# Transformer block with adaptive norm, latent attention and product-key expert layer

A Trainium2 kernel in Tile, and a series of changes to it. Each change is traced through the code, then its result is given.

The kernel traces one block for 512 tokens in four blocks of 128: modulated input projections, a pooling branch, six-head causal attention, an output projection with layer norm, and a product-key expert layer. Many matmuls on pe take operands split by act and dve or pool into high and low parts, and SBUF tiles come from tags with fixed slot counts, such as 33 for S2 and 17 for F. PSUM is divided into three mm, two tp, one ms and two A banks during the attention part. The attention loop staggers scores, normalisation, transposes and value products over units u, and the generators mg and mixes advance beside it. In the expert layer, blocks 0 to 2 are summed densely in PSUM, while block 3 gathers its rows by index in the generator sparse; the framework orders conflicting accesses by the order of the code.

## The inputs

The reference program's inputs, by name, type and shape:

~~~text
x: float32 [1, 512, 1024]
c: float32 [1, 1024]
positions: int32 [1, 512]
w_ada: float32 [1, 1024, 6144]
b_ada: float32 [1, 6144]
w_in: float32 [1, 1024, 960]
pool_w: float32 [1, 4, 64, 64]
pool_scale: float32 [1, 256]
q_norm_g: float32 [1, 384]
w_uq: float32 [1, 384, 1152]
kv_norm_g: float32 [1, 256]
w_ukv: float32 [1, 256, 1536]
w_out: float32 [1, 1024, 1024]
ln1_g: float32 [1, 1024]
ln1_b: float32 [1, 1024]
w_peer_q: float32 [1, 1024, 2048]
peer_keys: float32 [1, 8, 2, 128, 128]
peer_u: float32 [1, 16384, 1024]
peer_v: float32 [1, 16384, 1024]
ln2_g: float32 [1, 1024]
ln2_b: float32 [1, 1024]
~~~

## The kernel

This version passes the check below. Parts that the changes do not touch are left out, as marked.

~~~python
import math
from contextlib import ExitStack
import numpy as np
import concourse.bass as bass
import concourse.tile as tile
from concourse import mybir
from concourse._compat import with_exitstack
F32 = mybir.dt.float32
F32R = mybir.dt.float32r
BF = mybir.dt.bfloat16
I32 = mybir.dt.int32
U32 = mybir.dt.uint32
AF = mybir.ActivationFunctionType
ALU = mybir.AluOpType
AX = mybir.AxisListType
PSUM = bass.MemoryType.PSUM
DRAM = bass.MemoryType.DRAM
P = 128
D = 1024
S = 512
NT = S // P
KD = D // P
D_POOL = 256
Q_LORA = 384
KV_LORA = 256
NH = 6
NOPE = 128
ROPE = 64
PH = 8
NK = 128
NZ = 7
NTR = 2
TOPK = 16
ALPHA = 2.0 ** 0.25
LN_EPS = 1e-5
RMS_EPS = 1e-6
NEG = -1e30
C_ID, C_ONE, C_MASK, C_IOTA, C_INVC, C_COL = 0, 128, 256, 384, 512, 544
C_SEL = 560
C_N = 816
DT = 3
ND = DT * 128
TB = 16
R_TS = 0.12
R_G = (0.31, 0.31, 0.1)
N_RES = 4
N_BACK = 36
RAMP = 12
LAST = 6
LL = 3
N_F = 17
N_S2 = 33
SCF = 15
NPRE = 2
NTP = 0.42
GP = 2
NPRE2 = 8
def shape_consts():
# ... lines 59 to 73 left out
    c[:, C_COL + 4] = RMS_EPS
    c[:, C_COL + 5] = LN_EPS
    return c
def two_pi_pieces(n=5, bits=8):
    from fractions import Fraction
    r = Fraction(math.pi) * 2 + Fraction(2 * 1.2246467991473532e-16)
    out = []
    for _ in range(n):
        e = math.floor(math.log2(r))
        u = Fraction(2) ** (e - bits + 1)
        q = (r // u) * u
        out.append(float(q))
        r -= q
    return out
def layout(x, c, positions, w_ada, b_ada, w_in, pool_w, pool_scale, q_norm_g, w_uq,
           kv_norm_g, w_ukv, w_out, ln1_g, ln1_b, w_peer_q, peer_keys, peer_u, peer_v,
           ln2_g, ln2_b):
    A = {}
# ... lines 92 to 133 left out
def trace(ctx: ExitStack, tc: tile.TileContext, A, out):
# ... lines 135 to 137 left out
    cpool = ctx.enter_context(tc.tile_pool(name="cpool", bufs=1))
    psA = ctx.enter_context(tc.tile_pool(name="psA", bufs=2, space=PSUM))
    dram = ctx.enter_context(tc.tile_pool(name="dram", bufs=1, space=DRAM))
    stages = ctx.enter_context(ExitStack())
    def stage(name, space=None):
        kw = {"space": space} if space else {}
        st = stages.enter_context(ExitStack())
        return st, st.enter_context(tc.tile_pool(name=name, bufs=1, **kw))
# ... lines 146 to 149 left out
    BUFS = {"S2": N_S2, "F": N_F, "H": 4, "G": 2, "s": 8, "sm": 16, "sr": 1, "sa": 4}
    uid = [0]
    def T(tag, shape, dt=F32):
        uid[0] += 1
        return pools.get(tag, cpool).tile(list(shape), dt, name=f"{tag}_{uid[0]}", tag=tag, bufs=BUFS[tag])
    def row(dt=F32, n=S):
        return T("S2", [P, n], dt)
    def wide(dt=F32, shape=(P, D)):
        return T("F", shape, dt)
    def bank(tag="mm", bufs=3, shape=(P, S)):
        uid[0] += 1
        return psum.tile(list(shape), F32, name=f"ps_{uid[0]}", tag=tag, bufs=bufs)
    def a_bank():
        uid[0] += 1
        return psA.tile([P, S], F32, name=f"a_{uid[0]}", tag="A", bufs=2)
    def f(t):
        return t.bitcast(F32)
    def mm3(o, pairs, first=True, last=True):
        n = len(pairs)
        for i, (lh, ll, rh, rl) in enumerate(pairs):
            pe.matmul(o, lh, rh, start=first and i == 0, stop=False)
            pe.matmul(o, lh, rl, start=False, stop=False)
            pe.matmul(o, ll, rh, start=False, stop=last and i == n - 1)
    def low(lo, src, hi, eng=None):
        if eng is pool:
            pool.tensor_sub(lo, src, f(hi))
        else:
            dve.tensor_sub(lo, src, f(hi))
    def split(hi, lo, src, eng=None):
        act.activation(hi, src, AF.Copy)
        low(lo, src, hi, eng)
    jobs, live, ueng, lows = [], {}, [pool], []
    done = {"load": 0, "split": 0}
    def job(src, shape=(P, KD, P), eng=None, dst=None):
        jobs.append((src, shape, eng, dst))
        return len(jobs) - 1
    def load_to(i):
        while done["load"] < min(i, len(jobs)):
            n = done["load"]
            src, shape, _, _ = jobs[n]
            live[n] = wide(shape=shape)
            sync.dma_start(live[n], src)
            done["load"] += 1
    def split_to(i):
        while done["split"] < min(i, len(jobs)):
            n = done["split"]
            load_to(n + 1)
            _, shape, eng, dst = jobs[n]
            w = live.pop(n)
            if dst is None:
                hi, lo = live[n] = wide(F32R, shape), wide(F32R, shape)
                if eng == "u" and ueng[0] is dve:
                    act.activation(hi, w, AF.Copy)
                    lows.append((lo, w, hi))
                else:
                    split(hi, lo, w, ueng[n % len(ueng)] if eng == "u" else eng)
            else:
                dst(w)
            done["split"] += 1
    def low_now():
        while lows:
            low(*lows.pop(0))
    def weights(i, ahead=3):
        low_now()
        split_to(i + 1)
        load_to(i + 1 + ahead)
        split_to(i + 2)
        return live.pop(i)
    after, soon = [], []
    def flush():
        while after:
            after.pop(0)()
        while soon:
            after.append(soon.pop(0))
    cst = cpool.tile([P, C_N], F32, name="cst")
# ... lines 225 to 228 left out
    gc = cpool.tile([P, 23], F32, name="gc")
    ps_col, qg_col, kvg_col, l1g_col, l1b_col = gc[:, 0:2], gc[:, 2:5], gc[:, 5:7], gc[:, 7:15], gc[:, 15:23]
    cact = cpool.tile([P, 8], F32, name="cact")
    identb = cpool.tile([P, P], BF, name="identb")
    maskb = cpool.tile([P, P], BF, name="maskb")
    modc = cpool.tile([P, 4, 8], F32, name="modc")
    bcol = cpool.tile([P, 6 * KD], F32, name="bcol")
    sync.dma_start(cact, A["cc"])
    act.activation(cact, cact, AF.Silu)
    one = cpool.tile([P, 1], F32, name="one")
# ... lines 239 to 248 left out
    cz = cpool.tile([P, 2, KD, 32], F32, name="cz")
# ... lines 250 to 292 left out
    g2r = cpool.tile([P, D], F32, name="g2r")
    mods = {}
    wo = {}
    WO = (0, 1, 3, 2, 4, 5, 6, 7)
# ... lines 297 to 325 left out
    MAGIC = 12582912.0
    PI = 3.1415925
# ... lines 328 to 333 left out
    def load_mod(k):
        wa[k] = [wide(shape=(P, 4, 2, P)) for _ in range(2)]
        for b in range(2):
            sync.dma_start(wa[k][b], A["wada1"][k][:, 4 * b:4 * b + 4])
        xT[k] = row()
        sync.dma_start(xT[k], A["xT"][:, k])
        load_to(jz[k] + 1)
# ... lines 341 to 357 left out
    def mod_cols(k):
        acc = sums.pop(k)
        cols[k] = bank("tp", 2)
        for i in range(2):
            for b, a in enumerate(acc):
                pe.matmul(cols[k][:, i:i + 1], a[:, i], one, start=b == 0, stop=b == len(acc) - 1)
    def mod_h(k):
        p = cols.pop(k)
        s, b = modc[:, 0, k:k + 1], modc[:, 1, k:k + 1]
        dve.scalar_tensor_tensor(s, p[:, 1:2], 1.0, bcol[:, KD + k:KD + k + 1], op0=ALU.add, op1=ALU.add)
        dve.tensor_add(b, p[:, 0:1], bcol[:, k:k + 1])
        act.activation(hTh[k], xT[k], AF.Identity, bias=b, scale=s)
        act.activation(xT[k], xT[k], AF.Identity, bias=b, scale=s)
    def win_hi(k):
        load_to(jz[k] + 1)
        done["split"] = jz[k] + 1
        win[k] = wide(F32R, (P, NZ * P)), wide(F32R, (P, NZ * P)), live.pop(jz[k])
        act.activation(win[k][0], win[k][2], AF.Copy)
    def win_low(k):
        h, l, w = win[k]
        low(l, w, h)
        win[k] = h, l
# ... lines 380 to 404 left out
    def col_sc2(x):
        dve.tensor_scalar(modc[:, 2], x, 1.0, None, op0=ALU.add)
    def col_sh2(x):
        dve.tensor_mul(modc[:, 3], l1b_col, modc[:, 2])
        dve.tensor_add(modc[:, 3], modc[:, 3], x)
        dve.tensor_mul(modc[:, 2], modc[:, 2], l1g_col)
    def mods_gen():
        yield from mod_pe(2 * D, "g1")
        yield from mod_pe(4 * D, col=col_sc2)
        yield from mod_pe(3 * D, col=col_sh2)
# ... lines 415 to 450 left out
    split_to(jzp + 1)
    def rsqrt(s, v, t):
        dve.reciprocal(s, s)
        dve.tensor_mul(t, s, s)
        dve.tensor_mul(t, t, v)
        dve.tensor_scalar(t, t, -0.5, 1.5, op0=ALU.mult, op1=ALU.add)
        dve.tensor_mul(s, s, t)
# ... lines 458 to 460 left out
    def z_lora(nm, j, n, gcol, p):
# ... lines 462 to 465 left out
        def then():
            m = bank("tp", 2) if nm == "q" else bank("ms", 1)
            for t in range(NT):
                for i in range(n):
                    pe.matmul(m[:, t:t + 1], ms[nm][i][:, t * P:(t + 1) * P], ones[:, 0:1], start=i == 0, stop=i == n - 1)
            st = T("s", [P, 24])
            v, s = st[:, 0:4], st[:, 4:8]
            dve.tensor_scalar(v, m[:, :NT], 1.0 / (n * P), RMS_EPS, op0=ALU.mult, op1=ALU.add)
            act.activation(s, v, AF.Sqrt)
            rsqrt(s, v, st[:, 8:12])
            d = row()
            for t in range(NT):
                dve.tensor_scalar(d[:, t * P:(t + 1) * P], ident, s[:, t:t + 1], None, op0=ALU.mult)
            def then2():
                m = bank("ms", 1)
                pe.matmul(m, ones, d, start=True, stop=True)
                for i in range(n):
                    dve.scalar_tensor_tensor(z[nm][i], z[nm][i], gcol[:, i:i + 1], m, op0=ALU.mult, op1=ALU.mult)
                    zhl[nm].append((row(F32R), row(F32R)))
                    act.activation(zhl[nm][i][0], z[nm][i], AF.Copy)
                for i in range(n):
                    low(zhl[nm][i][1], z[nm][i], zhl[nm][i][0])
            return then2
        return then
    krT = row()
    def z_kr(r):
        t = row()
        dve.tensor_copy(t[:64], r[64:])
        dve.tensor_mul(t[:64], t[:64], sinT[:64])
        dve.tensor_mul(krT[:64], r[:64], cosT[:64])
        dve.tensor_add(krT[:64], krT[:64], t[:64])
        dve.tensor_copy(krT[64:], krT[:64])
    ch, cl = [], []
    def z_pool(j, g):
        wa, wb = row(), row()
        prev = g
        for step in (1, 2, 4, 8)[:2 * j + 2]:
            lo = 64 if step == (2, 8)[j] else 0
            nxt = wa if step in (1, 4) else wb
            if lo:
                act.activation(nxt[:lo], prev[:lo], AF.Copy)
            act.activation(nxt[lo:, :step], prev[lo:, :step], AF.Copy)
            dve.tensor_add(nxt[lo:, step:], prev[lo:, step:], prev[lo:, :S - step])
            prev = nxt
        m = prev
        dve.tensor_mul(m[:, :16], m[:, :16], cst[:, C_INVC + 16 * j:C_INVC + 16 * j + 16])
        dve.tensor_scalar(m[:, 16:], m[:, 16:], ccol(2 + j), None, op0=ALU.mult)
        dve.tensor_sub(m, m, g)
        def then():
            p = bank()
            pe.matmul(p, poolw[:, j * P:(j + 1) * P], m, start=True, stop=True)
            ch.append(row(F32R))
            cl.append(row(F32R))
            act.activation(ch[j], p, AF.Copy, scale=ps_col[:, j:j + 1])
            dve.scalar_tensor_tensor(cl[j], p, ps_col[:, j:j + 1], f(ch[j]), op0=ALU.mult, op1=ALU.subtract)
        later.append(then)
    later = []
    poolw = row()
    pool.dma_start(poolw[:, :2 * P], A["poolw"])
    zr = {}
    def z_keep(i, p):
        zr[i] = row()
        act.activation(zr[i], p, AF.Copy)
    mg = mods_gen()
    for j in range(2):
        kv_stats = z_lora("kv", j, 2, kvg_col, zp[j])
    z_keep(0, zp[5])
    z_keep(2, zp[6])
    q_stats = z_lora("q", 0, 3, qg_col, zp[2])
    zp8 = bank("tp", 2)
    split_to(juk[0] + 1)
    wh, wl = live.pop(jzp)
    for k in range(KD):
        mm3(zp8, [(wh[:, k], wl[:, k], hTh[k], hTl[k])], first=k == 0, last=k == KD - 1)
        next(mg)
        for _ in range(NTR):
            next(tables, None)
        if k == 3:
            kv_norm = kv_stats()
# ... lines 545 to 547 left out
    for _ in range(4):
        next(mg)
    kv_norm()
    q_norm = q_stats()
    for _ in tables:
        pass
    kT, qT, uqw = [], {}, [None]
    kv, q3 = zhl["kv"], zhl["q"]
    for m in range(2):
        wh, wl = weights(juk[m])
        for h in range(3):
            p = bank()
            mm3(p, [(wh[:, h, k], wl[:, h, k], *kv[k]) for k in range(2)])
            if h == 2 and m == 0:
                q_norm()
            next(mg, None)
            kT.append(row())
            act.activation(kT[-1], p, AF.Copy)
    act.activation(sinT, sinT, AF.Sin, scale=ccol(1))
    act.activation(cosT, cosT, AF.Sin)
    z_kr(zr[2])
    vR = T("G", [P, NT, NH * P])
    for n in range(2):
        wh, wl = weights(juv[n])
        for t in range(NT):
            p = bank()[:, :384]
            ts = slice(t * P, t * P + P)
            mm3(p, [(kv[k][0][:, ts], kv[k][1][:, ts], wh[:, k], wl[:, k]) for k in range(2)])
            act.activation(vR[:, t, n * 384:(n + 1) * 384], p, AF.Copy)
            flush()
            next(mg, None)
    def uq(m):
        if m % 2 == 0:
            uqw[0] = weights(juq[m // 2])
        wh, wl = uqw[0]
        p = bank()
        mm3(p, [(wh[:, m % 2, k], wl[:, m % 2, k], *q3[k]) for k in range(3)])
        if m >= 9:
            t = row()
            dve.tensor_mul(t, p, sinT)
            dve.tensor_add(qT[m - 3], qT[m - 3], t)
            return
        qT[m] = row()
        act.activation(qT[m], p, AF.Copy)
        if m >= 6:
            pool.tensor_mul(qT[m], qT[m], cosT)
    for m in (6, 7, 8, 9, 10, 11, 0, 1):
        uq(m)
        next(mg, None)
        if m in (6, 8):
            z_pool(m // 2 - 3, zr[m // 2 - 3])
    for t in later:
        t()
    scale = (NOPE + ROPE) ** -0.5
    units = [(h, i) for h in range(0, NH, 2) for i in range(NT)]
    PR = {}
    pTs = T("G", [P, 2, 10, P])
    def att_s(h, i):
        n = (i + 1) * P
        ps = [bank(), bank()]
        qs = slice(i * P, n)
        for d, p in enumerate(ps):
            pe.matmul(p[:, :n], qT[h + d][:, qs], kT[h + d][:, :n], start=True, stop=False)
        for d, p in enumerate(ps):
            pe.matmul(p[:, :n], qT[6 + h // 2][64 * d:64 * d + 64, qs], krT[64 * d:64 * d + 64, :n], start=False, stop=False)
        for d, p in enumerate(ps):
            pe.matmul(p[:, i * P:n], identb, maskb, start=False, stop=True)
        for d, p in enumerate(ps):
            st = T("s", [P, 4])
            dve.reduce_max(st[:, 0:1], p[:, :n], axis=AX.X)
            dve.tensor_scalar(st[:, 1:2], st[:, 0:1], -scale, None, op0=ALU.mult)
            e = row()
            act.activation(e[:, :n], p[:, :n], AF.Exp, bias=st[:, 1:2], scale=scale, accum_out=st[:, 2:3])
            PR[h + d, i] = e, st
    def att_n(h, i):
        e, st = PR[h, i]
        n = (i + 1) * P
        dve.reciprocal(st[:, 3:4], st[:, 2:3])
        dve.tensor_scalar(e[:, :n], e[:, :n], st[:, 3:4], None, op0=ALU.mult)
    def att_t(h, i):
        tp = bank("tp", 2, (P, NT, P))
        e, _ = PR.pop((h, i))
        for k in range(i + 1):
            pe.transpose(tp[:, k], e[:, k * P:(k + 1) * P], ident)
        o = i * (i + 1) // 2
        act.activation(pTs[:, h % 2, o:o + i + 1], tp[:, :i + 1], AF.Copy)
    def att_v(h):
        o = bank("ms", 1)
        for i in range(NT):
            for k in range(i + 1):
                pe.matmul(o[:, i * P:(i + 1) * P], vR[:, k, h * P:(h + 1) * P], pTs[:, h % 2, i * (i + 1) // 2 + k],
                          start=k == 0, stop=k == i)
        ch.append(row(F32R))
        cl.append(row(F32R))
        act.activation(ch[2 + h], o, AF.Copy)
        dve.tensor_sub(cl[2 + h], o, f(ch[2 + h]))
    def ln_stats(b, st):
        mv, s, v, t = st[:, 12:14], st[:, 14:15], st[:, 15:16], st[:, 16:17]
        dve.bn_aggr(mv, st[:, 0:12])
        dve.tensor_scalar(v, mv[:, 1:2], LN_EPS, None, op0=ALU.add)
        act.activation(s, v, AF.Sqrt)
        rsqrt(s, v, t)
        return mv[:, 0:1], s
    def layer_norm(x2):
        st = T("s", [P, 24])
        b = st[:, 0:12].rearrange("p (a c) -> p a c", a=2)
        for n in range(2):
            dve.bn_stats(b[:, n], x2[:, n * S:(n + 1) * S])
        m, s = ln_stats(b, st)
        dve.tensor_scalar(x2, x2, m, s, op0=ALU.subtract, op1=ALU.mult)
    def mix(t, inside, res):
        xr = wide()
        sync.dma_start(xr, A["xr"][t * P:(t + 1) * P])
        x2 = wide()
        ts = slice(t * P, t * P + P)
        ps = [bank(), bank()] if t % 2 else [a_bank(), a_bank()]
        for i, c in enumerate(WO):
            for n in range(2):
                mm3(ps[n], [(ch[c][:, ts], cl[c][:, ts], *wo[c, n])], first=i == 0, last=i == KD - 1)
            if i == 5:
                inside()
            yield
        for n in range(2):
            ns = slice(n * S, n * S + S)
            dve.tensor_mul(x2[:, ns], ps[n], mods["g1"][:, ns])
            dve.scalar_tensor_tensor(x2[:, ns], xr[:, ns], ALPHA, x2[:, ns], op0=ALU.mult, op1=ALU.add)
        layer_norm(x2)
        res.append(x2)
    xn = []
    mixes = {0: mix(0, lambda: None, xn)}
    for u in range(len(units) + 3):
        if u < len(units):
            att_s(*units[u])
        for d in range(2):
            if 1 <= u <= len(units):
                h, i = units[u - 1]
                att_n(h + d, i)
        for d in range(2):
            if u >= 3 and units[u - 3][1] == NT - 1:
                att_v(units[u - 3][0] + d)
            if 2 <= u < len(units) + 2:
                h, i = units[u - 2]
                att_t(h + d, i)
            if u > len(units) + d:
                next(mixes[0])
            next(mg, None)
            flush()
        if u in (0, 4):
            for m in range(2):
                uq(u // 2 + 2 + m)
        if u in (6, 7, 9, 10):
            split_to(jwo[(6, 7, 9, 10).index(u)] + 1)
    split_to(jwo[7] + 1)
    for _ in mg:
        pass
    hh_t = [T("H", [P, 4, S], F32R) for _ in range(2)]
    hl_t = [T("H", [P, 4, S], F32R) for _ in range(2)]
    h2h = [hh_t[k // 4][:, k % 4] for k in range(KD)]
    h2l = [hl_t[k // 4][:, k % 4] for k in range(KD)]
    x1d = [dram.tile([P, D], F32, name=f"x1d{t}") for t in range(NT)]
    h2r = {}
    def transpose_h2(t, xn):
        ts = slice(t * P, t * P + P)
        full = wide(shape=(P, KD, P))
        for q in range(2):
            tp = bank("tp", 2, (P, 4, P))
            for k in range(4):
                pe.transpose(tp[:, k], xn[:, (4 * q + k) * P:(4 * q + k + 1) * P], ident)
            for k in range(4):
                kk = 4 * q + k
                a, b = modc[:, 2, kk:kk + 1], modc[:, 3, kk:kk + 1]
                act.activation(full[:, kk], tp[:, k], AF.Identity, bias=b, scale=a)
            dve.tensor_copy(hh_t[q][:, :, ts], full[:, 4 * q:4 * q + 4])
            dve.tensor_sub(hl_t[q][:, :, ts], full[:, 4 * q:4 * q + 4], f(hh_t[q][:, :, ts]))
        if t >= DT:
            h2r[t] = wide()
            for q in range(2):
                tp = bank("tp", 2, (P, 4, P))
                for k in range(4):
                    pe.transpose(tp[:, k], full[:, 4 * q + k], ident)
                act.activation(h2r[t][:, q * S:(q + 1) * S], tp.rearrange("p a b -> p (a b)"), AF.Copy)
    back, bf = {}, [None]
    NBF = 6
# ... lines 731 to 746 left out
        def gelu():
            if i >= NBF:
                back[i] = T("B", [P, ND])
            else:
                if i % 2 == 0:
                    bf[0] = wide()
                back[i] = bf[0][:, i % 2 * ND:(i % 2 + 1) * ND]
            act.activation(back[i], p, AF.Gelu)
        gelus.append(gelu)
    upart = [iter(())]
    def u_part():
        if next(upart[0], 0) == 0:
            upart[0] = u_parts()
            next(upart[0], 0)
    def u_step():
        for _ in upart[0]:
            pass
        n = nu[0]
        for _ in u_parts():
            pass
        return nu[0] > n
# ... lines 768 to 807 left out
    def top16(sets):
        for vals, idx, src in sets:
            dve.max(vals[:, 0:8], src)
        for vals, idx, src in sets:
            dve.max_index(idx[:, 0:8], vals[:, 0:8], src)
        for vals, idx, src in sets:
            dve.match_replace(src, vals[:, 0:8], src, NEG)
        for vals, idx, src in sets:
            dve.max(vals[:, 8:16], src)
        for vals, idx, src in sets:
            dve.max_index(idx[:, 8:16], vals[:, 8:16], src)
# ... lines 819 to 827 left out
        def then():
            p = bank("tp", 2, (P, NT, NK))
            for t in range(NT):
                pe.matmul(p[:, t], q[:, t * P:(t + 1) * P], key, start=True, stop=True)
            sc.append(row() if m < SCF else wide()[:, :S])
            sc[m] = sc[m].rearrange("p (t i) -> p t i", t=NT)
            act.activation(sc[m], p, AF.Copy)
        after.append(then)
    def top_first(m):
        top16([(v16[t][:, m // 2, m % 2], i16[t][:, m // 2, m % 2], sc[m][:, t]) for t in range(NT)])
    def pair_sums(h, eng):
        cands[h] = (row() if h < 7 else wide())[:, :NT * 64].rearrange("p (t c) -> p t c", t=NT)
        for t in range(0, NT, 2):
            for o, a0, na, nb in ((0, 0, 1, 16), (16, 1, 3, 8), (40, 4, 4, 4), (56, 8, 8, 1)):
                v = vis[t // 2][:, 0, :, h]
                dst = cands[h][:, t:t + 2, o:o + na * nb]
                s1, s2 = v[:, :, 0, a0:a0 + na], v[:, :, 1, 0:nb]
                if na > 1 and nb > 1:
                    dst = dst.rearrange("p t (a b) -> p t a b", a=na)
                    s1, s2 = s1.unsqueeze(3), s2.unsqueeze(2)
                eng.tensor_add(dst, s1.to_broadcast(dst.shape), s2.to_broadcast(dst.shape))
    def top_pairs(h):
        cd = cands.pop(h)
        top16([(sv16[t][:, h], pos16[t][:, h], cd[:, t]) for t in range(NT)])
    g2 = mod_pe(5 * D, "g2", dst=g2r)
    for m in range(16):
        peer_scores(m)
        next(g2, None)
        if m:
            top_first(m - 1)
            if m % 2 == 0:
                pair_sums(m // 2 - 1, pool)
            elif m > 1:
                top_pairs(m // 2 - 1)
    u_step()
    flush()
    u_step()
    top_first(15)
    pair_sums(7, dve)
    top_pairs(7)
    sb_front.close()
    ps_front.close()
    sb_main, main = stage("sb_main")
    pools["B"] = main
    sb_top, pools["sm"] = stage("sb_top")
    pools["sm2"] = pools["gp3"] = pools["bt"] = pools["sm"]
    ps_g, psg = stage("ps_g", PSUM)
    BUFS.update(B=N_BACK, W=4, sm2=2, gp3=2, bt=2, Y=1)
    sel = {}
    def top_second(t):
        H = PH
        sv, pos = sv16[t], pos16[t]
        g = T("sm", [P, H, TOPK])
        dve.tensor_sub(g, sv, sv[:, :, 0:1].to_broadcast([P, H, TOPK]))
        yield 0.17
        act.activation(g, g, AF.Exp)
        j, a, b, u = (T("sm", [P, H, TOPK]) for _ in range(4))
        dve.tensor_copy(j, pos)
        yield 0.17
        dve.tensor_scalar(a, j, 0.125, -1.4375, op0=ALU.mult, op1=ALU.add)
        yield 0.17
        dve.tensor_scalar(a, a, MAGIC, -MAGIC, op0=ALU.add, op1=ALU.add)
        yield 0.17
        dve.tensor_scalar(u, j, 0.25, -6.375, op0=ALU.mult, op1=ALU.add)
        yield 0.17
        dve.tensor_scalar(u, u, MAGIC, -MAGIC, op0=ALU.add, op1=ALU.add)
        yield 0.17
        dve.scalar_tensor_tensor(a, a, 0.0, u, op0=ALU.max, op1=ALU.max)
        yield 0.17
        dve.scalar_tensor_tensor(a, j, -48.0, a, op0=ALU.add, op1=ALU.max)
        yield 0.17
        dve.tensor_scalar(u, a, 8.0, 8.0, op0=ALU.mult, op1=ALU.add)
        yield 0.17
        dve.tensor_scalar(b, a, 4.0, 24.0, op0=ALU.mult, op1=ALU.add)
        yield 0.17
        dve.tensor_tensor(u, u, b, op=ALU.min)
        yield 0.17
        dve.scalar_tensor_tensor(u, a, 48.0, u, op0=ALU.add, op1=ALU.min)
        yield 0.17
        dve.tensor_scalar(b, a, 0.0, 8.0, op0=ALU.is_equal, op1=ALU.mult)
# ... lines 908 to 927 left out
        for n in range(3):
# ... lines 929 to 932 left out
            yield 0.17
        d = T("sm", [P, 2, 8, H], BF)
        dve.tensor_sub(d, ib[:, :, 8:], ib[:, :, :8])
        yield 0.17
        v = T("F", [P, 2, 8, TOPK * H], BF)
        for s in range(2):
            vs = v[:, s].rearrange("p e (k h) -> p e k h", h=H)
# ... lines 940 to 944 left out
        for n, e in ((1, 4), (2, 2), (3, 1)):
# ... lines 946 to 950 left out
            if e > 1:
                dve.tensor_add(lo, lo, hi)
                yield 0.1 + e / 8
        res = T("sm", [P, TOPK * H]), T("sm", [P, TOPK * H])
        for s in range(2):
            dve.tensor_add(res[s], v[:, s, 0], v[:, s, 1])
            yield 0.2
        sel[t] = res[0], res[1], gate
    iotab = cpool.tile([P, P], BF, name="iotab")
    dve.tensor_copy(iotab, iota)
    NQ = P // 4
    Gd = dram.tile([P, ND // TB, NK, TB], F32, name="Gd")
    def g_prep(t):
        i1, i2, gate = sel.pop(t)
        iT, gT, gP = T("sm2", [P, NQ // 2, 2, 8, 2], BF), T("sm", [P, P]), T("gp3", [P, NQ // 2, 3, 8, 2], BF)
        eight = lambda x: x.rearrange("p (q j) -> p q j", j=8)
        twice = lambda x: eight(x).unsqueeze(3).to_broadcast([P, NQ // 2, 8, 2])
        for x, y in ((gate, None), (i2, iT[:, :, 0]), (i1, iT[:, :, 1])):
            uid[0] += 1
            p = psg.tile([P, S], F32, name=f"tr_{uid[0]}", tag="tr", bufs=2)[:, :P]
            pe.transpose(p, x, ident)
            if y is None:
                act.activation(gT, p, AF.Copy)
            else:
                act.activation(y, twice(p), AF.Copy)
        for n in range(3):
            dve.tensor_copy(gP[:, :, n], twice(gT))
            if n < 2:
                dve.tensor_sub(eight(gT), eight(gT), gP[:, :, n, :, 0])
        return iT, gP
    def pairs(x, n):
        return x.rearrange("p a j d -> p (a j) d").unsqueeze(2).to_broadcast([P, n, P // 2, 2])
    def g_tiles():
        PB, L = TB // 4, LL
        oo, pp, parts, stg = {}, {}, {0: g_prep(0)}, None
        rows = lambda x: x.rearrange("p a j (i d) -> p (a j) i d", d=2)
        iota16 = iotab.rearrange("p (i d) -> p i d", d=2).unsqueeze(1).to_broadcast([P, 16, P // 2, 2])
        for q in range(DT * NQ + L + 1):
            t, i = divmod(q, NQ)
            if q % 2 == 0 and 2 <= q <= DT * NQ:
                o1, g = oo[q - 2], parts[(q - 2) // NQ][1][:, (q - 2) % NQ // 2]
                one = o1[0][:, 1:2].rearrange("p a j i -> p a (j i)").to_broadcast([P, 2, 8 * P])
                o1.append(wide(BF, (P, 2, 8, P)))
                dve.tensor_mul(rows(o1[1]), one, pairs(g[:, 1:], 16))
            if q % 2 == 0 and t < DT:
                oo[q] = [wide(BF, (P, 2, 8, P))]
                dve.tensor_tensor(rows(oo[q][0]), iota16, pairs(parts[t][0][:, i // 2], 16), op=ALU.is_equal)
            if q % 2 == 0 and 2 <= q <= DT * NQ:
                dve.tensor_mul(rows(o1[0][:, 1:2]), rows(o1[0][:, 1:2]), pairs(g[:, :1], 8))
            if L <= q < DT * NQ + L:
                j0 = (q - L) % 2 * 4
                ones2, rest = oo.pop(q - L) if j0 else oo[q - L]
                if not j0:
                    oo[q - L + 1] = oo.pop(q - L)
                uid[0] += 1
                p = pp[q - L] = psg.tile([P, 4, P], F32, name=f"gp_{uid[0]}", tag="gp", bufs=4)
                for j in range(4):
                    for n, x in enumerate((rest[:, 0], rest[:, 1], ones2[:, 1])):
                        pe.matmul(p[:, j], ones2[:, 0, j0 + j], x[:, j0 + j], start=n == 0, stop=n == 2)
            if q > L:
                r = q - L - 1
                if r % PB == 0:
                    stg = T("G", [P, NK, TB])
                act.activation(stg[:, :, r % PB * 4:r % PB * 4 + 4], pp.pop(r).rearrange("p t i -> p i t"), AF.Copy)
                if r % PB == PB - 1:
                    sync.dma_start(Gd[:, r // PB], stg)
            if t + 1 < DT:
                if i == 0:
                    nxt, spent = top_second(t + 1), 0.0
                while spent < NTP * i:
                    spent += next(nxt, 99.0)
                if i == NQ - 5 - GP:
                    for _ in nxt:
                        pass
                if i == NQ - 1 - GP:
                    parts[t + 1] = g_prep(t + 1)
            yield KD * R_G[min(t, DT - 1)]
    Gt, GG = {}, 8
    cnt, ns = [0.0], [0]
    def beside(gen, rate):
        for w in gen:
            cnt[0] += rate * KD + (w or 0)
            while cnt[0] >= 1.0:
                cnt[0] -= 1.0
                u_part()
    for _ in range(NPRE):
        u_step()
    ueng[:] = [dve]
    first = [top_second(DT), top_second(0)]
    def both():
        for _ in first[0]:
            next(first[1], None)
            yield 0
    beside(both(), R_TS)
    i1, i2, gate3 = sel.pop(DT)
    ci = T("sm", [P, P])
    dve.scalar_tensor_tensor(ci, i1, 128.0, i2, op0=ALU.mult, op1=ALU.add)
    cidx = cpool.tile([P, P], I32, name="cidx")
    dve.tensor_copy(cidx, ci)
    g3 = cpool.tile([P, P], F32, name="g3")
    dve.tensor_copy(g3, gate3)
    aT = cpool.tile([P, P], F32, name="a3")
    AHEAD = 3
    def gather(table, k):
        g = wide()
        pool.indirect_dma_start(out=g, out_offset=None, in_=table, in_offset=bass.IndirectOffsetOnAxis(ap=cidx[:, k:k + 1], axis=0))
        return g
    def late_rows():
        l1 = [wide() for _ in range(2)]
        for j in range(2):
            pool.dma_start(l1[j], A["lnr"][j:j + 1].to_broadcast([P, D]))
            yield
        for t in range(2, NT):
            x = wide()
            pool.dma_start(x, x1d[t])
            for _ in range(4):
                yield
            pool.tensor_mul(x, x, l1[0])
            for _ in range(3):
                yield
            pool.tensor_add(x, x, l1[1])
            pool.dma_start(x1d[t], x)
            yield
    def sparse():
        q = [gather(A["u"], k) for k in range(AHEAD - 1)]
        for k in range(P):
            if k + AHEAD <= P:
                q.append(gather(A["u"], k + AHEAD - 1))
            g = q.pop(0)
            dve.scalar_tensor_tensor(g, g, 1.0, h2r[DT], op0=ALU.mult, op1=ALU.mult, accum_out=aT[:, k:k + 1])
            yield
        act.activation(aT, aT, AF.Gelu)
        q = [gather(A["v"], k) for k in range(AHEAD - 1)]
        dve.tensor_mul(aT, aT, g3)
        y3 = T("Y", [P, D])
        extra = late_rows()
        for k in range(P):
            if k >= P // 2:
                next(extra, None)
            if k + AHEAD <= P:
                q.append(gather(A["v"], k + AHEAD - 1))
            g = q.pop(0)
            if k == 0:
                dve.tensor_scalar(y3, g, aT[:, 0:1], None, op0=ALU.mult)
            else:
                dve.scalar_tensor_tensor(y3, g, aT[:, k:k + 1], y3, op0=ALU.mult, op1=ALU.add)
            yield
        load_ln2([DT])
        yield
        finish(DT, [y3[:, n * S:(n + 1) * S] for n in range(2)], pool, True)
    side = sparse()
    for _ in first[1]:
        pass
    for _ in range(NPRE2):
        u_part()
    beside(g_tiles(), 0)
    for _ in range(N_RES):
        u_step()
    ps_g.close()
    sb_top.close()
    sb_w, pools["W"] = stage("sb_w")
    pools["Y"] = pools["W"]
    ps_acc, psacc = stage("ps_acc", PSUM)
    accs = [[psacc.tile([P, S], F32, name=f"acc{t}{n}") for n in range(2)] for t in range(DT)]
    V, Vhl, W = {}, {}, {}
    VL = 2
    def v_load(j):
        if j < NK:
            V[j] = wide()
            sync.dma_start(V[j], A["v"][j * P:(j + 1) * P])
    def g_load(g):
        if g * GG < NK:
            Gt[g] = T("G", [P, ND // TB, GG, TB])
            sync.dma_start(Gt[g], Gd[:, :, g * GG:(g + 1) * GG])
    def v_prep(j):
        if j < NK:
# ... lines 1127 to 1129 left out
            W[j] = T(tag, [P, ND], F32R), T(tag, [P, ND], F32R)
            Vhl[j] = wide(F32R), wide(F32R)
            act.activation(Vhl[j][0], v, AF.Copy)
            dve.tensor_mul(w3, w3, Gt[j // GG][:, :, j % GG])
            act.activation(W[j][0], w, AF.Copy)
            low(Vhl[j][1], v, Vhl[j][0])
            low(W[j][1], w, W[j][0])
            used[0] = j + 1
    def v_mm(t, n, js):
        ts, ns = slice(t * P, t * P + P), slice(n * S, n * S + S)
        mm3(accs[t][n], [(W[j][0][:, ts], W[j][1][:, ts], Vhl[j][0][:, ns], Vhl[j][1][:, ns]) for j in js],
            first=js[0] == 0, last=js[-1] == NK - 1)
    ln2, x1s = [], {}
    def load_ln2(ts):
        if not ln2:
            for j in range(2):
                ln2.append(wide())
                sync.dma_start(ln2[j], A["lnr"][2 + j:3 + j].to_broadcast([P, D]))
        x = T("G", [P, len(ts), D]) if len(ts) > 1 else wide(shape=(P, 1, D))
        for i, t in enumerate(ts):
            x1s[t] = x[:, i]
            sync.dma_start(x1s[t], x1d[t])
    def finish(t, acc, queue=sync, aside=False):
        x = x1s.pop(t)
        st = T("s", [P, 24])
        b = st[:, 0:12].rearrange("p (a c) -> p a c", a=2)
        halves = [slice(n * S, n * S + S) for n in range(2)]
        for n, ns in enumerate(halves):
            dve.tensor_mul(acc[n], acc[n], g2r[:, ns])
            dve.scalar_tensor_tensor(x[:, ns], x[:, ns], ALPHA, acc[n], op0=ALU.mult, op1=ALU.add)
            dve.bn_stats(b[:, n], x[:, ns])
        m, s = ln_stats(b, st)
        if aside:
            nm = st[:, 17:18]
            dve.scalar_tensor_tensor(nm, m, -1.0, s, op0=ALU.mult, op1=ALU.mult)
            act.activation(x, x, AF.Identity, bias=nm, scale=s)
            pool.tensor_mul(x, x, ln2[0])
            pool.tensor_add(x, x, ln2[1])
            queue.dma_start(out[t * P:(t + 1) * P], x)
            return
        for ns in halves:
            dve.scalar_tensor_tensor(x[:, ns], x[:, ns], m, ln2[0][:, ns], op0=ALU.subtract, op1=ALU.mult)
            dve.scalar_tensor_tensor(x[:, ns], x[:, ns], s, ln2[1][:, ns], op0=ALU.mult, op1=ALU.add)
            queue.dma_start(out[t * P:(t + 1) * P, ns], x[:, ns])
    NB = ND // TB - 1
    Gt[0] = T("G", [P, NB + 1, GG, TB])
    sync.dma_start(Gt[0][:, :NB], Gd[:, :NB, :GG])
    sync.dma_start(Gt[0][:, NB], Gd[:, NB, :GG])
    for j in range(VL):
        v_load(j)
    v_prep(0)
    nu0, ns0 = nu[0], ns[0]
    NJ = 2 * NK - nu0 - RAMP - 4
    np_, nl = [1], [VL]
    for j in range(NK):
# ... lines 1185 to 1187 left out
        if j == 2:
            g_load(1)
        while nu[0] < min(NK, nu0 - (nu0 - NK) * (j + 1) // (NK - 8)) and u_step():
            pass
        while np_[0] < j + 2 + (LAST - 1) * max(0, j + 1 + RAMP - NK) // (RAMP - LAST):
            v_prep(np_[0])
# ... lines 1194 to 1216 left out
def kernel(**inputs):
# ... lines 1218 to 1222 left out
    for name, a in arrays.items():
        aps[name] = nc.dram_tensor(f"in_{name}", a.shape, mybir.dt.from_np(a.dtype), kind="ExternalInput").ap()
    out = nc.dram_tensor("out_0", (S, D), F32, kind="ExternalOutput").ap()
# ... lines 1226 to 1230 left out
~~~

## The check

Each version is built for the chip and then run in the instruction-level simulator with its race detector on. The run must end, and the outputs must be finite and agree with the reference within bounds. A version can fail by a data race (a PSUM bank conflict among them), a semaphore race, a deadlock, NaN or inf, wrong values, a read of memory that it has not written, or a refusal by the build. The simulator fills memory that was never written with NaN and refuses most reads of bytes that still belong to an earlier tile. Tile gives a tile its slot at its first write; tiles of one tag take their slots in the order in which the code first writes them, while other ready work may be reordered; a deadlock over slots is found when the kernel is built.

## Change 1, to the kernel above

~~~diff
--- before.py
+++ after.py
@@ -599,26 +599,23 @@
     for t in later:
         t()
     scale = (NOPE + ROPE) ** -0.5
-    units = [(h, i) for h in range(0, NH, 2) for i in range(NT)]
+    units = [(h, i) for h in range(NH) for i in range(NT)]
     PR = {}
     pTs = T("G", [P, 2, 10, P])
     def att_s(h, i):
         n = (i + 1) * P
-        ps = [bank(), bank()]
+        p = bank()
         qs = slice(i * P, n)
-        for d, p in enumerate(ps):
-            pe.matmul(p[:, :n], qT[h + d][:, qs], kT[h + d][:, :n], start=True, stop=False)
-        for d, p in enumerate(ps):
-            pe.matmul(p[:, :n], qT[6 + h // 2][64 * d:64 * d + 64, qs], krT[64 * d:64 * d + 64, :n], start=False, stop=False)
-        for d, p in enumerate(ps):
-            pe.matmul(p[:, i * P:n], identb, maskb, start=False, stop=True)
-        for d, p in enumerate(ps):
-            st = T("s", [P, 4])
-            dve.reduce_max(st[:, 0:1], p[:, :n], axis=AX.X)
-            dve.tensor_scalar(st[:, 1:2], st[:, 0:1], -scale, None, op0=ALU.mult)
-            e = row()
-            act.activation(e[:, :n], p[:, :n], AF.Exp, bias=st[:, 1:2], scale=scale, accum_out=st[:, 2:3])
-            PR[h + d, i] = e, st
+        r0 = 64 * (h % 2)
+        pe.matmul(p[:, :n], qT[h][:, qs], kT[h][:, :n], start=True, stop=False)
+        pe.matmul(p[:, :n], qT[6 + h // 2][r0:r0 + 64, qs], krT[r0:r0 + 64, :n], start=False, stop=False)
+        pe.matmul(p[:, i * P:n], identb, maskb, start=False, stop=True)
+        st = T("s", [P, 4])
+        dve.reduce_max(st[:, 0:1], p[:, :n], axis=AX.X)
+        dve.tensor_scalar(st[:, 1:2], st[:, 0:1], -scale, None, op0=ALU.mult)
+        e = row()
+        act.activation(e[:, :n], p[:, :n], AF.Exp, bias=st[:, 1:2], scale=scale, accum_out=st[:, 2:3])
+        PR[h, i] = e, st
     def att_n(h, i):
         e, st = PR[h, i]
         n = (i + 1) * P
@@ -675,28 +672,23 @@
         res.append(x2)
     xn = []
     mixes = {0: mix(0, lambda: None, xn)}
-    for u in range(len(units) + 3):
+    for u in range(len(units) + 4):
         if u < len(units):
             att_s(*units[u])
-        for d in range(2):
-            if 1 <= u <= len(units):
-                h, i = units[u - 1]
-                att_n(h + d, i)
-        for d in range(2):
-            if u >= 3 and units[u - 3][1] == NT - 1:
-                att_v(units[u - 3][0] + d)
-            if 2 <= u < len(units) + 2:
-                h, i = units[u - 2]
-                att_t(h + d, i)
-            if u > len(units) + d:
-                next(mixes[0])
-            next(mg, None)
-            flush()
-        if u in (0, 4):
-            for m in range(2):
-                uq(u // 2 + 2 + m)
-        if u in (6, 7, 9, 10):
-            split_to(jwo[(6, 7, 9, 10).index(u)] + 1)
+        if 1 <= u <= len(units):
+            att_n(*units[u - 1])
+        if 3 <= u < len(units) + 3:
+            att_t(*units[u - 3])
+        if u > len(units):
+            next(mixes[0])
+        if u >= 4 and units[u - 4][1] == NT - 1:
+            att_v(units[u - 4][0])
+        next(mg, None)
+        flush()
+        if u in (1, 5, 9, 13):
+            uq(u // 4 + 2)
+        if u in (12, 15, 18, 21):
+            split_to(jwo[u // 3 - 4] + 1)
     split_to(jwo[7] + 1)
     for _ in mg:
         pass
~~~

The attention loop now handles one head per unit instead of two, with att_t, att_v, uq and the jwo splits moved to new values of u. Two things are to be checked: whether the S2 and F slots suffice while uq(5) keeps the q3 rows and juq weights in use until u = 13, and whether mixes[0] and the remaining mg work can hold their PSUM banks without a cyclic wait.

Head h now occupies u = 4h to 4h + 3, and an `e` row lives from `att_s` to `att_t` three units later, so four are in use. At u = 11 the S2 rows are six of q3, five of qT, four of kT, `krT`, four `e`, eight in ch and cl and the four of wo[0, 0] and wo[0, 1], which `uq(4)` split ahead at u = 9: 32 of 33. At u = 13, with qT[5] added and head 2 finished, they are 31. `uq(5)` skips `weights` because 5 is odd, so it asks for one S2 row and one mm bank but no F slot. The juq pair is freed once `uq(5)` has run.

`mix(0)` first runs at u = 25 and takes both A banks; attention uses only mm, tp and ms. The banks are freed after a multiply by `mods["g1"]`, the first item of `mods_gen`. By then `next(mg, None)` and its like have been called at least 34 times before the loop and 25 times inside it, while the printed lines advance `mod_pe` for all of g2r by just sixteen `next(g2, None)` calls. The rest of `mods_gen` writes modc, which `mix(0)` never reads. Every wait runs one way.

Verdict: it passes the check.

Result: the version passed the check.

## Change 2, to the kernel above

~~~diff
--- before.py
+++ after.py
@@ -495,7 +495,7 @@
         dve.tensor_mul(krT[:64], r[:64], cosT[:64])
         dve.tensor_add(krT[:64], krT[:64], t[:64])
         dve.tensor_copy(krT[64:], krT[:64])
-    ch, cl = [], []
+    ch, cl = {}, {}
     def z_pool(j, g):
         wa, wb = row(), row()
         prev = g
@@ -514,8 +514,8 @@
         def then():
             p = bank()
             pe.matmul(p, poolw[:, j * P:(j + 1) * P], m, start=True, stop=True)
-            ch.append(row(F32R))
-            cl.append(row(F32R))
+            ch[j] = row(F32R)
+            cl[j] = row(F32R)
             act.activation(ch[j], p, AF.Copy, scale=ps_col[:, j:j + 1])
             dve.scalar_tensor_tensor(cl[j], p, ps_col[:, j:j + 1], f(ch[j]), op0=ALU.mult, op1=ALU.subtract)
         later.append(then)
@@ -596,8 +596,6 @@
         next(mg, None)
         if m in (6, 8):
             z_pool(m // 2 - 3, zr[m // 2 - 3])
-    for t in later:
-        t()
     scale = (NOPE + ROPE) ** -0.5
     units = [(h, i) for h in range(0, NH, 2) for i in range(NT)]
     PR = {}
@@ -637,8 +635,8 @@
             for k in range(i + 1):
                 pe.matmul(o[:, i * P:(i + 1) * P], vR[:, k, h * P:(h + 1) * P], pTs[:, h % 2, i * (i + 1) // 2 + k],
                           start=k == 0, stop=k == i)
-        ch.append(row(F32R))
-        cl.append(row(F32R))
+        ch[2 + h] = row(F32R)
+        cl[2 + h] = row(F32R)
         act.activation(ch[2 + h], o, AF.Copy)
         dve.tensor_sub(cl[2 + h], o, f(ch[2 + h]))
     def ln_stats(b, st):
@@ -692,9 +690,10 @@
                 next(mixes[0])
             next(mg, None)
             flush()
-        if u in (0, 4):
-            for m in range(2):
-                uq(u // 2 + 2 + m)
+        if u in (1, 2, 5, 6):
+            uq(u + 1 - u // 5 * 2)
+        elif u in (11, 12):
+            later[u - 11]()
         if u in (6, 7, 9, 10):
             split_to(jwo[(6, 7, 9, 10).index(u)] + 1)
     split_to(jwo[7] + 1)
~~~

The pool-branch matmuls in later move to units 11 and 12 of the attention loop, ch and cl become dictionaries, and uq(2) to uq(5) run one per unit. Two things are to be checked: whether the S2 slots suffice with poolw and both z_pool results live until u = 12, and whether every qT, ch and cl entry is written before att_s or mixes[0] reads it.

`poolw` and the two `m` rows are three S2 rows that now last to u = 11 or 12; the four pool rows of ch and cl are not yet taken. With every row that u = 6 touches counted, even those that `att_t` frees in it, six qT, four kT, `krT`, six q3, six `e`, four rows from `att_v(0)` and `att_v(1)`, the four of wo[0, 0] and wo[0, 1] that `uq(4)` split ahead and these three make 34, but `att_t` frees two `e` before `uq(5)` takes qT[5], so at most 32 of 33 are held at once. The q3 rows are then free. The split at the end of u = 10 brings the wo rows to twelve and the total to 33 of 33; at u = 11 the matmuls of `att_s` are the last to read three qT, two kT and `krT`, so the first `later` call adds two rows to 27, and its bank joins the two of `att_s`, which is three of three in mm. The slots suffice.

`u + 1 - u // 5 * 2` gives 2, 3, 4, 5 at u = 1, 2, 5, 6. `att_s` first reads qT[2] and qT[3] at u = 4, and qT[4] and qT[5] at u = 8. `later` sets ch[0] at u = 11 and ch[1] at u = 12. `mixes[0]` steps once at u = 13 and twice at u = 14, with columns 0, 1, 3; ch[3] dates from u = 6. Keys no longer depend on the order of insertion, so each entry precedes its reader.

Verdict: it passes the check.

Result: the version passed the check.

## Change 3, on top of change 2

This one passes the check and is taken as given; later changes start from it.

~~~diff
--- before.py
+++ after.py
@@ -567,13 +567,18 @@
     act.activation(cosT, cosT, AF.Sin)
     z_kr(zr[2])
     vR = T("G", [P, NT, NH * P])
+    vw = [None]
+    def v_part(n, t):
+        if t == 0:
+            vw[0] = weights(juv[n])
+        wh, wl = vw[0]
+        p = bank()[:, :384]
+        ts = slice(t * P, t * P + P)
+        mm3(p, [(kv[k][0][:, ts], kv[k][1][:, ts], wh[:, k], wl[:, k]) for k in range(2)])
+        act.activation(vR[:, t, n * 384:(n + 1) * 384], p, AF.Copy)
     for n in range(2):
-        wh, wl = weights(juv[n])
         for t in range(NT):
-            p = bank()[:, :384]
-            ts = slice(t * P, t * P + P)
-            mm3(p, [(kv[k][0][:, ts], kv[k][1][:, ts], wh[:, k], wl[:, k]) for k in range(2)])
-            act.activation(vR[:, t, n * 384:(n + 1) * 384], p, AF.Copy)
+            v_part(n, t)
             flush()
             next(mg, None)
     def uq(m):
~~~

## Change 4, on top of change 3

~~~diff
--- before.py
+++ after.py
@@ -1059,22 +1059,21 @@
         g = wide()
         pool.indirect_dma_start(out=g, out_offset=None, in_=table, in_offset=bass.IndirectOffsetOnAxis(ap=cidx[:, k:k + 1], axis=0))
         return g
-    def late_rows():
+    def late_rows(t):
         l1 = [wide() for _ in range(2)]
         for j in range(2):
             pool.dma_start(l1[j], A["lnr"][j:j + 1].to_broadcast([P, D]))
             yield
-        for t in range(2, NT):
-            x = wide()
-            pool.dma_start(x, x1d[t])
-            for _ in range(4):
-                yield
-            pool.tensor_mul(x, x, l1[0])
-            for _ in range(3):
-                yield
-            pool.tensor_add(x, x, l1[1])
-            pool.dma_start(x1d[t], x)
-            yield
+        x = wide()
+        pool.dma_start(x, x1d[t])
+        for _ in range(4):
+            yield
+        pool.tensor_mul(x, x, l1[0])
+        for _ in range(3):
+            yield
+        pool.tensor_add(x, x, l1[1])
+        pool.dma_start(x1d[t], x)
+        yield
     def sparse():
         q = [gather(A["u"], k) for k in range(AHEAD - 1)]
         for k in range(P):
@@ -1087,7 +1086,7 @@
         q = [gather(A["v"], k) for k in range(AHEAD - 1)]
         dve.tensor_mul(aT, aT, g3)
         y3 = T("Y", [P, D])
-        extra = late_rows()
+        extra = late_rows(DT)
         for k in range(P):
             if k >= P // 2:
                 next(extra, None)
@@ -1098,10 +1097,10 @@
                 dve.tensor_scalar(y3, g, aT[:, 0:1], None, op0=ALU.mult)
             else:
                 dve.scalar_tensor_tensor(y3, g, aT[:, k:k + 1], y3, op0=ALU.mult, op1=ALU.add)
-            yield
-        load_ln2([DT])
-        yield
-        finish(DT, [y3[:, n * S:(n + 1) * S] for n in range(2)], pool, True)
+            if k == P - 12:
+                load_ln2([DT])
+            yield
+        yield from finish_steps(DT, [y3[:, n * S:(n + 1) * S] for n in range(2)], pool, True)
     side = sparse()
     for _ in first[1]:
         pass
@@ -1153,7 +1152,10 @@
         for i, t in enumerate(ts):
             x1s[t] = x[:, i]
             sync.dma_start(x1s[t], x1d[t])
-    def finish(t, acc, queue=sync, aside=False):
+    def finish(*a, **kw):
+        for _ in finish_steps(*a, **kw):
+            pass
+    def finish_steps(t, acc, queue=sync, aside=False):
         x = x1s.pop(t)
         st = T("s", [P, 24])
         b = st[:, 0:12].rearrange("p (a c) -> p a c", a=2)
@@ -1162,10 +1164,18 @@
             dve.tensor_mul(acc[n], acc[n], g2r[:, ns])
             dve.scalar_tensor_tensor(x[:, ns], x[:, ns], ALPHA, acc[n], op0=ALU.mult, op1=ALU.add)
             dve.bn_stats(b[:, n], x[:, ns])
-        m, s = ln_stats(b, st)
+            yield
+        mv, s, v = st[:, 12:14], st[:, 14:15], st[:, 15:16]
+        dve.bn_aggr(mv, st[:, 0:12])
+        dve.tensor_scalar(v, mv[:, 1:2], LN_EPS, None, op0=ALU.add)
+        yield
+        act.activation(s, v, AF.Sqrt)
+        rsqrt(s, v, st[:, 16:17])
+        m = mv[:, 0:1]
         if aside:
             nm = st[:, 17:18]
             dve.scalar_tensor_tensor(nm, m, -1.0, s, op0=ALU.mult, op1=ALU.mult)
+            yield
             act.activation(x, x, AF.Identity, bias=nm, scale=s)
             pool.tensor_mul(x, x, ln2[0])
             pool.tensor_add(x, x, ln2[1])
~~~

late_rows now handles only block DT, load_ln2([DT]) moves to k == P - 12, and finish becomes the stepped generator finish_steps. Two things are to be checked: whether every x1d block that finish reads has been multiplied by l1[0] and increased by l1[1], and whether the earlier F slots for ln2 and x1s and the added yields let the side generator run to its end.

In the version it starts from, `late_rows` loops `for t in range(2, NT)`, so blocks 2 and 3 are each loaded from x1d, multiplied by `l1[0]`, increased by `l1[1]` and written back. Now `late_rows(DT)` runs its body once with t = 3. `layer_norm` only subtracts m and multiplies by s, so it supplies no gain or bias, and the diff moves the step for x1d[2] nowhere else. Block 2 is one of the DT = 3 dense blocks; `finish_steps(2, ...)` pops that x and adds `ALPHA` times it to the expert sum. Output rows 256 to 383 therefore carry a residual without the first norm's gain and bias.

At the other place, `extra` starts at k = 64 and writes x1d[3] on its tenth step, k = 73, well before `load_ln2([DT])` at k = 116. The two l1 tiles and x have had their last use by then, and ln2 and x1s ask for three slots. The added yields concern block 3 only. All bytes read have been written, so the fault shows only as wrong numbers.

Verdict: it gives wrong values.

Result: the version gave wrong values.

~~~text
output 0 (1, 512, 1024): relative error 2.197e-01 (under 2e-2 is asked for); farthest at (0, 261, 856): 22.042064666748047 for 10.73194694519043
~~~
